# Rescheduling the end of the first layer's GLU product and the start of its output projection: operand preparation, scratch-tile reuse and spacing of the weight-remainder work

A Trainium2 kernel in Tile, reviewed for correctness before it was run.

## The reference

~~~python
import math
import jax, jax.numpy as jnp
from jax import lax
import numpy as np
D_MODEL = 1024
BATCH = 1
SEQ = 1024
DEPTH = 2
CHUNK = 64
N_EVEN = (DEPTH + 1) // 2
N_ODD = DEPTH // 2
EPS = 1e-6
S5_WIDTH = D_MODEL
S5_GROUP = 16
S5_GROUPS = S5_WIDTH // S5_GROUP
S5_STATE = 64
RET_HEADS = 8
RET_DK = D_MODEL // (2 * RET_HEADS)
RET_DV = D_MODEL // RET_HEADS
RET_QK = RET_HEADS * RET_DK
RET_WIDTH = RET_HEADS * RET_DV
ROPE_BASE = 10000.0
AB_IN = 2 * S5_WIDTH + 2 * RET_QK + 2 * RET_WIDTH
AB_MIX = S5_WIDTH + RET_WIDTH
CONV_WIDTH = D_MODEL
CONV_K = 31
C_IN = 3 * CONV_WIDTH
kernel_name = 'hybrid_s5_retention_conformer_conv'
def rmsnorm(x, g):
    xf = x.astype(jnp.float32)
    y = xf * lax.rsqrt(jnp.mean(xf * xf, axis=-1, keepdims=True) + EPS)
    return (y * g.astype(jnp.float32)).astype(x.dtype)
def _complex_affine_combine(e1, e2):
    a1r, a1i, b1r, b1i = e1
    a2r, a2i, b2r, b2i = e2
    ar = a2r * a1r - a2i * a1i
    ai = a2r * a1i + a2i * a1r
    br = a2r * b1r - a2i * b1i + b2r
    bi = a2r * b1i + a2i * b1r + b2i
    return ar, ai, br, bi
def s5_mixer(u, a_re, a_im, log_dt, b_re, b_im, c_re, c_im, d_skip, glu_w, glu_b):
    f32 = jnp.float32
    bsz, seq, _ = u.shape
    n_chunks = seq // CHUNK
    uf = u.astype(f32)
    are, aim = a_re.astype(f32), a_im.astype(f32)
    dt = jnp.exp(log_dt.astype(f32))[:, None]
    mag = jnp.exp(are * dt)
    lb_re = mag * jnp.cos(aim * dt)
    lb_im = mag * jnp.sin(aim * dt)
    nr, ni = lb_re - 1.0, lb_im
    den = are * are + aim * aim
    coef_re = (nr * are + ni * aim) / den
    coef_im = (ni * are - nr * aim) / den
    bre, bim = b_re.astype(f32), b_im.astype(f32)
    bb_re = coef_re[..., None] * bre - coef_im[..., None] * bim
    bb_im = coef_re[..., None] * bim + coef_im[..., None] * bre
    cre, cim = c_re.astype(f32), c_im.astype(f32)
    dsk = d_skip.astype(f32).reshape(S5_GROUPS, S5_GROUP)
    a_r = jnp.broadcast_to(lb_re, (CHUNK, 1, S5_GROUPS, S5_STATE))
    a_i = jnp.broadcast_to(lb_im, (CHUNK, 1, S5_GROUPS, S5_STATE))
    u_blk = uf.reshape(bsz, n_chunks, CHUNK, S5_GROUPS, S5_GROUP).transpose(1, 2, 0, 3, 4)
    def chunk_step(carry, u_c):
        s_re, s_im = carry
        bu_re = jnp.einsum('tbgh,gnh->tbgn', u_c, bb_re)
        bu_im = jnp.einsum('tbgh,gnh->tbgn', u_c, bb_im)
        pr, pim, zr, zi = lax.associative_scan(
            _complex_affine_combine, (a_r, a_i, bu_re, bu_im), axis=0)
        xr = zr + pr * s_re - pim * s_im
        xi = zi + pr * s_im + pim * s_re
        y = (jnp.einsum('tbgn,ghn->tbgh', xr, cre)
             - jnp.einsum('tbgn,ghn->tbgh', xi, cim)
             + dsk * u_c)
        return (xr[-1], xi[-1]), y
    init = (jnp.zeros((bsz, S5_GROUPS, S5_STATE), f32),
            jnp.zeros((bsz, S5_GROUPS, S5_STATE), f32))
    _, y = lax.scan(chunk_step, init, u_blk)
    y = y.transpose(2, 0, 1, 3, 4).reshape(bsz, seq, S5_WIDTH)
    y = jax.nn.gelu(y)
    y = y * jax.nn.sigmoid(y @ glu_w.astype(f32) + glu_b.astype(f32))
    return y.astype(u.dtype)
def rope(x, positions):
    half = x.shape[-1] // 2
    freqs = ROPE_BASE ** (-jnp.arange(half, dtype=jnp.float32) / half)
    ang = positions.astype(jnp.float32)[:, None] * freqs[None, :]
    cos = jnp.cos(ang)[None, :, None, :]
    sin = jnp.sin(ang)[None, :, None, :]
    x1, x2 = x[..., :half], x[..., half:]
    return jnp.concatenate([x1 * cos - x2 * sin, x1 * sin + x2 * cos], axis=-1)
def retention(q, k, v):
    f32 = jnp.float32
    bsz, seq = q.shape[0], q.shape[1]
    n_chunks = seq // CHUNK
    positions = jnp.arange(seq, dtype=jnp.int32)
    q = rope(q.astype(f32), positions) * (RET_DK ** -0.5)
    k = rope(k.astype(f32), positions)
    v = v.astype(f32)
    log_g = jnp.log(1.0 - 2.0 ** (-5.0 - jnp.arange(RET_HEADS, dtype=f32)))
    idx = jnp.arange(CHUNK, dtype=f32)
    intra = jnp.exp(log_g[:, None, None] * jnp.abs(idx[:, None] - idx[None, :]))
    qc = q.reshape(bsz, n_chunks, CHUNK, RET_HEADS, RET_DK)
    kc = k.reshape(bsz, n_chunks, CHUNK, RET_HEADS, RET_DK)
    vc = v.reshape(bsz, n_chunks, CHUNK, RET_HEADS, RET_DV)
    scores = jnp.einsum('bnihd,bnjhd->bnhij', qc, kc) * intra
    intra_out = jnp.einsum('bnhij,bnjhe->bnihe', scores, vc)
    k_dec = jnp.exp(log_g[None, :] * (CHUNK - 1 - idx)[:, None])
    kv = jnp.einsum('bnjhd,jh,bnjhe->bnhde', kc, k_dec, vc)
    chunk_decay = jnp.exp(log_g * CHUNK)[:, None, None]
    def state_step(s, kv_n):
        return chunk_decay * s + kv_n, s
    _, s_prev = lax.scan(state_step, jnp.zeros((bsz, RET_HEADS, RET_DK, RET_DV), f32),
                         kv.transpose(1, 0, 2, 3, 4))
    s_prev = s_prev.transpose(1, 0, 2, 3, 4)
    q_dec = jnp.exp(log_g[None, :] * (idx + 1.0)[:, None])
    cross = jnp.einsum('bnihd,ih,bnhde->bnihe', qc, q_dec, s_prev)
    out = (intra_out + cross).reshape(bsz, seq, RET_HEADS, RET_DV)
    mu = jnp.mean(out, axis=-1, keepdims=True)
    var = jnp.mean(jnp.square(out - mu), axis=-1, keepdims=True)
    out = (out - mu) * lax.rsqrt(var + EPS)
    return out.reshape(bsz, seq, RET_WIDTH)
def mixer_ab(h, w_in, a_re, a_im, log_dt, b_re, b_im, c_re, c_im, d_skip,
             glu_w, glu_b, w_out):
    bsz, seq, _ = h.shape
    proj = h @ w_in
    cuts = np.cumsum([S5_WIDTH, S5_WIDTH, RET_QK, RET_QK, RET_WIDTH]).tolist()
    u_s5, g_s5, q, k, v, g_ret = jnp.split(proj, cuts, axis=-1)
    y_s5 = s5_mixer(u_s5, a_re, a_im, log_dt, b_re, b_im, c_re, c_im, d_skip, glu_w, glu_b)
    y_s5 = y_s5 * jax.nn.silu(g_s5)
    q = q.reshape(bsz, seq, RET_HEADS, RET_DK)
    k = k.reshape(bsz, seq, RET_HEADS, RET_DK)
    v = v.reshape(bsz, seq, RET_HEADS, RET_DV)
    y_ret = retention(q, k, v).astype(h.dtype) * jax.nn.silu(g_ret)
    return jnp.concatenate([y_s5, y_ret], axis=-1) @ w_out
def mixer_conv(h, w_in, conv_w, conv_b, ln_g, ln_b, w_out):
    proj = h @ w_in
    a, b, g = jnp.split(proj, 3, axis=-1)
    u = a * jax.nn.sigmoid(b)
    u = lax.conv_general_dilated(
        u, conv_w[:, None, :].astype(u.dtype), window_strides=(1,),
        padding=[(CONV_K - 1, 0)], dimension_numbers=('NWC', 'WIO', 'NWC'),
        feature_group_count=CONV_WIDTH) + conv_b
    uf = u.astype(jnp.float32)
    mu = jnp.mean(uf, axis=-1, keepdims=True)
    var = jnp.mean(jnp.square(uf - mu), axis=-1, keepdims=True)
    uf = (uf - mu) * lax.rsqrt(var + EPS) * ln_g.astype(jnp.float32) + ln_b.astype(jnp.float32)
    u = jax.nn.silu(uf).astype(h.dtype) * jax.nn.silu(g)
    return u @ w_out
def setup_inputs(seed: int = 0) -> dict:
    key = jax.random.key(seed)
    ks = jax.random.split(key, 24)
    f32 = jnp.float32
    nrm = lambda k, shape, s: jax.random.normal(k, shape, f32) * s
    G, N, H = S5_GROUPS, S5_STATE, S5_GROUP
    a_re = -0.5 + nrm(ks[4], (N_EVEN, G, N), 0.01)
    a_im = math.pi * jnp.arange(N, dtype=f32)[None, None, :] + nrm(ks[5], (N_EVEN, G, N), 0.01)
    log_dt = jax.random.uniform(ks[6], (N_EVEN, G), f32, math.log(1e-3), math.log(1e-1))
    return {
        'x': nrm(ks[0], (BATCH, SEQ, D_MODEL), 1.0),
        'norm_g': 1.0 + nrm(ks[1], (DEPTH, D_MODEL), 0.01),
        'final_g': 1.0 + nrm(ks[2], (D_MODEL,), 0.01),
        'w_in_ab': nrm(ks[3], (N_EVEN, D_MODEL, AB_IN), D_MODEL ** -0.5),
        's5_a_re': a_re,
        's5_a_im': a_im,
        's5_log_dt': log_dt,
        's5_b_re': nrm(ks[7], (N_EVEN, G, N, H), (2.0 * H) ** -0.5),
        's5_b_im': nrm(ks[8], (N_EVEN, G, N, H), (2.0 * H) ** -0.5),
        's5_c_re': nrm(ks[9], (N_EVEN, G, H, N), (2.0 * N) ** -0.5),
        's5_c_im': nrm(ks[10], (N_EVEN, G, H, N), (2.0 * N) ** -0.5),
        's5_d': nrm(ks[11], (N_EVEN, S5_WIDTH), 1.0),
        's5_glu_w': nrm(ks[12], (N_EVEN, S5_WIDTH, S5_WIDTH), S5_WIDTH ** -0.5),
        's5_glu_b': nrm(ks[13], (N_EVEN, S5_WIDTH), 0.01),
        'w_out_ab': nrm(ks[14], (N_EVEN, AB_MIX, D_MODEL), AB_MIX ** -0.5),
        'w_in_c': nrm(ks[15], (N_ODD, D_MODEL, C_IN), D_MODEL ** -0.5),
        'conv_w': nrm(ks[16], (N_ODD, CONV_K, CONV_WIDTH), CONV_K ** -0.5),
        'conv_b': nrm(ks[17], (N_ODD, CONV_WIDTH), 0.01),
        'conv_ln_g': 1.0 + nrm(ks[18], (N_ODD, CONV_WIDTH), 0.01),
        'conv_ln_b': nrm(ks[19], (N_ODD, CONV_WIDTH), 0.01),
        'w_out_c': nrm(ks[20], (N_ODD, CONV_WIDTH, D_MODEL), CONV_WIDTH ** -0.5),
    }
def reference(x, norm_g, final_g, w_in_ab, s5_a_re, s5_a_im, s5_log_dt, s5_b_re,
              s5_b_im, s5_c_re, s5_c_im, s5_d, s5_glu_w, s5_glu_b, w_out_ab,
              w_in_c, conv_w, conv_b, conv_ln_g, conv_ln_b, w_out_c):
    for layer in range(DEPTH):
        h = rmsnorm(x, norm_g[layer])
        i = layer // 2
        if layer % 2 == 0:
            x = x + mixer_ab(h, w_in_ab[i], s5_a_re[i], s5_a_im[i], s5_log_dt[i],
                             s5_b_re[i], s5_b_im[i], s5_c_re[i], s5_c_im[i], s5_d[i],
                             s5_glu_w[i], s5_glu_b[i], w_out_ab[i])
        else:
            x = x + mixer_conv(h, w_in_c[i], conv_w[i], conv_b[i], conv_ln_g[i],
                               conv_ln_b[i], w_out_c[i])
    return rmsnorm(x, final_g)
_drawn_inputs = setup_inputs
def setup_inputs(seed=0):
    import zlib
    import numpy as np
    out = dict(_drawn_inputs(seed))
    spreads = {}
    factors = {'norm_g': 5.542,
     'final_g': 30.85,
     's5_a_re': 64.0,
     's5_a_im': 50.504,
     's5_log_dt': 51.168,
     's5_b_re': 64.0,
     's5_b_im': 64.0,
     's5_c_re': 64.0,
     's5_c_im': 64.0,
     's5_glu_b': 8.0,
     'conv_b': 8.0,
     'conv_ln_g': 49.534,
     'conv_ln_b': 47.93}
    for name, (base, spread) in spreads.items():
        noise = np.random.default_rng([zlib.crc32(name.encode()), seed]).standard_normal(out[name].shape)
        drawn = base * np.exp(spread * noise) if base else spread * noise
        out[name] = __import__('jax').numpy.asarray(drawn.astype(out[name].dtype))
    for name, factor in factors.items():
        out[name] = (out[name] * factor).astype(out[name].dtype)
    return out
~~~

## The kernel before

This version passed the check below.

Parts that the change does not touch are left out, as marked.

~~~python
import math
from contextlib import ExitStack, nullcontext, contextmanager
from itertools import chain, islice
import numpy as np
import concourse.bass as bass
import concourse.tile as tile
from concourse import mybir
from concourse.masks import make_identity
F32 = mybir.dt.float32
F32R = mybir.dt.float32r
I32 = mybir.dt.int32
AF = mybir.ActivationFunctionType
ALU = mybir.AluOpType
PSUM = bass.MemoryType.PSUM
DRAM = bass.MemoryType.DRAM
P = 128
D = 1024
T = 1024
KB = 8
HALF = 512
NH = 8
EPS = 1e-6
CONV_K = 31
MAGIC = 12582912.0
N0, HOLD = 5, 1
WARM = 14
WAIT = 8
IDLE = 5
TWICE = ("wo", "cb", "ca", "cg")
LO_V = {f"g{i}" for i in range(1, 10)} | {"u4", "u5", "u6"}
G0 = 3
TP = 6
LOWS = 24
AHEAD = (0, 1, 2)
P_ORDER = ([(1, nb) for nb in range(4)] + [(2, nb) for nb in range(4)] +
           [(i, nb) for i in (6, 7) for nb in range(4)] + [(4, nb) for nb in range(4)])
V_ORDER = (1, 2, 6, 7, 3, 4, 5)
G_ORDER = ((1, 0), (2, 0), (1, 1), (2, 1)) + tuple((i, j) for i in (6, 7, 4, 5, 3) for j in range(2))
# ... lines 39 to 45 left out
class Trunk:
    TAPS = (8, 7)
# ... lines 48 to 50 left out
    def pool(self, name, bufs=1, space=None, stack=None, side=None):
# ... lines 52 to 56 left out
        return (stack or self.ctx).enter_context(self.tc.tile_pool(name=name, bufs=bufs, **kw))
    def bank(self, name, aux=True):
        p = self.ps_aux if aux else self.ps_mm
        return p.tile([P, HALF], F32, name=name, tag="aux" if aux else "mm")
    def vec(self, which, kb):
        return self.vecs[:, which * KB + kb: which * KB + kb + 1]
    def plan(self):
        A = self.A
# ... lines 65 to 95 left out
    def wload(self, src, name):
        if name[0] in "VG" and src is None:
            return self.wload_quarter(name)
        if src is None:
            return self.wload_sums(name)
        key, twice = name[:-2], name[:2] in TWICE and name[:-2] + "_1" in self.wnames
        if twice and key in self.lo_d:
            return self.wload_again(src, name, self.lo_d[key])
# ... lines 104 to 107 left out
        if twice and name.endswith("_0"):
            self.lo_d[key] = self.dram.tile([P, D], F32, name=f"lo_{key}")
            self.nc.sync.dma_start(self.lo_d[key], done[1][:].rearrange("p k n -> p (k n)").bitcast(F32))
        return done
    def wload_again(self, src, name, low):
        nc = self.nc
        wf = self.wp.tile([P, D], F32, name=f"wf_{name}", tag="wf", bufs=3)
        wh = self.wp.tile([P, KB, P], F32R, name=f"wh_{name}", tag="wh", bufs=3)
        fl = "p k n -> p (k n)"
        nc.sync.dma_start(wf[:], src.rearrange(fl))
        nc.scalar.copy(wh[:].rearrange(fl), wf[:])
        if name in ("woc3_1", "woc4_1"):
            tiles = [self.op_tile(self.opA, "A1", f"wl{i}_{name}") for i in range(2)]
            for i, t in enumerate(tiles):
                self.early_low = nc.sync.dma_start(t[:].bitcast(F32), low[:, i * HALF:(i + 1) * HALF])
            return wh, Halves(tiles)
        wl = self.wp.tile([P, KB, P], F32R, name=f"wl_{name}", tag="wl", bufs=3)
# ... lines 125 to 127 left out
    def wload_f32(self, src, name):
        wf = self.wp.tile([P, D], F32, name=f"wf_{name}", tag="wf", bufs=3)
        self.nc.sync.dma_start(wf[:], src if len(src.shape) == 2 else src.rearrange("p k n -> p (k n)"))
        return wf
    def wload_split(self, wf, name, e):
        wh = self.wp.tile([P, KB, P], F32R, name=f"wh_{name}", tag="wh", bufs=3)
        wl = self.wp.tile([P, KB, P], F32R, name=f"wl_{name}", tag="wl", bufs=3)
        fl = "p k n -> p (k n)"
        self.nc.scalar.copy(wh[:].rearrange(fl), wf[:])
        e.tensor_tensor(wl[:].rearrange(fl), wf[:], wh[:].rearrange(fl).bitcast(F32), op=ALU.subtract)
        return wh, wl
    def wload_sums(self, name):
# ... lines 140 to 147 left out
    def quarter_sums(self, pool, g, k, e):
        j, c = k // 2, slice(k % 2 * HALF, (k % 2 + 1) * HALF)
        a, d = [], self.qs_d[g]
        for q, (r, tag) in enumerate(((0, "wa"), (4, "wb"), (6, "wc"), (2, "wd"))):
            a.append(pool.tile([P, HALF], F32, name=f"{g}a{q}_{k}", tag=tag, bufs=2))
            self.nc.sync.dma_start(a[q][:], self.A["w_" + g.lower()][r + j].rearrange("p k n -> p (k n)")[:, c])
        a11, s3, s2, s4 = (t[:] for t in a)
        for i in (7, 6, 3, 5):
            if (i, j) not in d:
                d[i, j] = self.dram.tile([P, D], F32, name=f"{g}s{i}_{j}")
# ... lines 158 to 163 left out
    def input_sums(self, pool, kb):
        nc, a = self.nc, []
        for q, tag in enumerate(("wa", "wb", "wc", "wd")):
            a.append(pool.tile([P, HALF], F32, name=f"xa{q}_{kb}", tag=tag, bufs=2))
            nc.sync.dma_start(a[q][:], self.A["xT"][kb + 4 * (q // 2), :, q % 2 * HALF:(q % 2 + 1) * HALF])
        return kb, [t[:] for t in a]
    def input_sums_made(self, kb, a):
# ... lines 171 to 179 left out
        for i, t in ((2, x22), (3, x12), (4, x21), (1, x11)):
            if i not in self.xt_d:
                self.xt_d[i] = self.dram.tile([4, P, HALF], F32, name=f"xt{i}")
            nc.sync.dma_start(self.xt_d[i][kb], t)
    def weight_low(self, pool, k, tags, bufs, e=None):
# ... lines 185 to 187 left out
        f = pool.tile([P, HALF], F32, name=f"lf_{k}", tag=tags[k % 2][0], bufs=bufs)
        hi = pool.tile([P, HALF], F32R, name=f"lh_{k}", tag=tags[k % 2][1], bufs=bufs)
# ... lines 190 to 192 left out
        if key not in self.lo_d:
            self.lo_d[key] = self.dram.tile([P, D], F32, name=f"lo_{key}")
        self.nc.sync.dma_start(self.lo_d[key][:, c], hi[:].bitcast(F32))
    def weight_sums(self, pool, k):
        nb, c = k // 2, slice(k % 2 * HALF, (k % 2 + 1) * HALF)
        v, a = self.nc.vector, []
        for q, (r, tag) in enumerate(((0, "wa"), (4, "wb"), (12, "wc"), (8, "wd"))):
            a.append(pool.tile([P, HALF], F32, name=f"a{q}_{k}", tag=tag, bufs=2))
            self.nc.sync.dma_start(a[q][:], self.A["w_out"][r + nb].rearrange("p k n -> p (k n)")[:, c])
        a11, s3, s2, s4 = (t[:] for t in a)
        for i in (7, 6, 3, 5):
            if (i, nb) not in self.ws_d:
                self.ws_d[i, nb] = self.dram.tile([P, D], F32, name=f"ws{i}_{nb}")
# ... lines 206 to 211 left out
    def wload_pieces(self, src, name, pieces, lo):
        nc = self.nc
        wf = self.wp.tile([P, D], F32, name=f"wf_{name}", tag="wf", bufs=3)
        wh = self.wp.tile([P, KB, P], F32R, name=f"wh_{name}", tag="wh", bufs=3)
        wl = self.wp.tile([P, KB, P], F32R, name=f"wl_{name}", tag="wl", bufs=3)
        yield wh, wl
        fl = "p k n -> p (k n)"
        for i in range(pieces):
            c = slice(i * D // pieces, (i + 1) * D // pieces)
            nc.sync.dma_start(wf[:, c], src.rearrange(fl)[:, c])
            h = wh[:].rearrange(fl)[:, c]
            nc.scalar.copy(h, wf[:, c])
            lo[i].tensor_tensor(wl[:].rearrange(fl)[:, c], wf[:, c], h.bitcast(F32), op=ALU.subtract)
            yield
    def mm3(self, ps, w, kb, x, start, stop):
# ... lines 227 to 241 left out
    def op_tile(self, pool, tag, name):
        return pool.tile([P, HALF], F32R, name=name, tag=tag)
    def run(self):
# ... lines 245 to 247 left out
        self.wp = self.pool("wp")
        self.opA = self.pool("opA", 16)
        self.dram = self.pool("dram", 1, DRAM)
        self.ident = self.cp.tile([P, P], F32, name="ident")
        make_identity(nc, self.ident)
        self.ones = self.cp.tile([P, P], F32, name="ones")
        nc.vector.memset(self.ones[:], 1.0)
        self.ones_r = self.cp.tile([P, P], F32R, name="ones_r")
        nc.vector.tensor_copy(self.ones_r[:], self.ones[:])
        self.epst = self.cp.tile([P, 1], F32, name="epst")
        nc.vector.memset(self.epst[:], EPS)
        self.warm = self.cp.tile([P, 1], F32, name="warm")
        nc.scalar.copy(self.warm[:], self.ones[:, 0:1])
        dt = lambda n, shape: self.dram.tile(shape, F32, name=n)
# ... lines 262 to 266 left out
        self.yn_d = dt("yn_d", [D, T])
        self.yr_d = dt("yr_d", [D, T])
        self.x1_d = dt("x1_d", [D, T])
        self.ux_d = dt("ux_d", [D, HALF])
# ... lines 271 to 279 left out
    def layer0_front(self, st):
# ... lines 281 to 287 left out
        ssum = ev.tile([P, T], F32, name="ssum")
        self.vecs = self.cp.tile([P, 7 * KB], F32, name="vecs")
        xt = {}
        def squares(kb):
# ... lines 292 to 295 left out
            sq = ev.tile([P, T], F32, name=f"sq_{kb}", tag="sq", bufs=2)
# ... lines 297 to 304 left out
        for kb in range(KB):
# ... lines 306 to 311 left out
            t = xt[kb] = ev.tile([P, T], F32, name=f"x_{kb}", tag="xin", bufs=8)
            g = self.vec(V_NG0, kb)
            for h in range(2):
# ... lines 315 to 320 left out
                elif h == 0:
                    xdma = nc.sync.dma_start(t[:], A["xT"][kb])
                xh = self.op_tile(self.opA, f"A{h}", f"xh_{kb}_{h}")
                xl = self.op_tile(self.opA, f"A{h}", f"xl_{kb}_{h}")
                nc.scalar.mul(xh[:], t[:, c], g)
                xl_ins = nc.vector.scalar_tensor_tensor(xl[:], t[:, c], g, xh[:].bitcast(F32),
                                                        op0=ALU.mult, op1=ALU.subtract)
                xs[h][kb] = (xh, xl)
            if kb == KB - 2:
                split = xl_ins
        with self.tc.issue_after(split.ins):
            for kb in range(KB):
                squares(kb)
# ... lines 334 to 345 left out
        self.R = self.mid.tile([P, T], F32, name="R0")
        self.Rtok = self.mid.tile([P, 8], F32, name="Rtok")
# ... lines 348 to 362 left out
        def u_block(nb):
            ut = uv.tile([P, 8, P], F32, name=f"ut_{nb}", tag="ut", bufs=2)
# ... lines 365 to 375 left out
        def gate_block(nb, w, dst):
            gt = uv.tile([P, T], F32, name=f"gt_{nb}", tag="ut", bufs=2)
# ... lines 378 to 386 left out
        with self.tc.issue_after(xdma.ins), self.tc.issue_after(r_diag.ins):
            zero = ev.tile([P, P], F32, name="zero")
# ... lines 389 to 404 left out
        for nb in range(8, 24):
            B = (nb - 8) // 2
# ... lines 407 to 431 left out
    def square_sum(self, pool, t, nb, h, key, accs):
        nc = self.nc
        tag = "sacc" if nb == 0 else "cs" if (key, nb, h) == ("s1", KB - 1, 0) else "ev"
        sq = pool.tile([P, HALF], F32, name=f"{key}q{nb}_{h}", tag=tag, bufs=3 if tag == "ev" else 1)
# ... lines 436 to 443 left out
    def chained(self, made, last=None):
        for ins in made:
            if last is not None:
                self.tc.add_manual_dep(ins.ins, last.ins.name, mybir.DependencyInfo(
# ... lines 448 to 468 left out
    def spread(self, ps, r4, pool, name, tag="dg", bufs=1):
        nb = r4.shape[1]
        dg = pool.tile([P, 4, P], F32, name=f"{name}_dg", tag=tag, bufs=bufs)[:, :nb, :]
# ... lines 472 to 474 left out
    def rstd(self, parts, pool, name, idle=0, banks=None):
# ... lines 476 to 478 left out
        bank = (lambda nm: banks.tile([P, HALF], F32, name=nm, tag="cn")) if banks else self.bank
# ... lines 480 to 486 left out
        r4 = pool.tile([P, 4], F32, name=f"{name}_r4", tag="r4", bufs=2)[:, :nb]
# ... lines 488 to 492 left out
    def s5_params(self, sp, tp):
# ... lines 494 to 496 left out
        NP = 32
        def t(shape=(NP,), dt=F32, keep=None):
            n_[0] += 1
            if keep:
                return sp.tile([P, *shape], dt, name=keep)
            return tp.tile([P, *shape], dt, name=f"s5t{n_[0]}", tag=f"s5t_{'x'.join(map(str, shape))}_{dt}",
# ... lines 503 to 511 left out
        def load(name, shape, pool=sp):
            q = pool.tile([P, *shape], F32, name=f"s5_{name}")
# ... lines 514 to 516 left out
        are, aim, ldt = prm[:, 0, :], prm[:, 1, :], prm[:, 2, :]
        br, bi = load("s5_br", (NP, 16), tp), load("s5_bi", (NP, 16), tp)
        self.cr, self.nci = load("s5_cr", (NP, 16)), load("s5_ci", (NP, 16))
        self.cbr, self.cbni = load("s5_cbr", (NP, 32)), load("s5_cbi", (NP, 32))
# ... lines 521 to 662 left out
        x2 = [tp.tile([P, 2, NP, 16], F32, name=f"s5bb{i}", tag="sq", bufs=2) for i in range(2)]
# ... lines 664 to 671 left out
    def big(self, name, tag, bufs):
        return self.s5.tile([P, 4, P], F32, name=name, tag=tag, bufs=bufs)
# ... lines 674 to 680 left out
    def s5_tables(self, B):
# ... lines 682 to 694 left out
        W3 = w.tile([P, 2, 4, P], F32, name=f"W3_{B}", tag="W3", bufs=2)
# ... lines 696 to 702 left out
    def s5_states(self, B):
# ... lines 704 to 707 left out
        U = w.tile([P, 8, P], F32, name=f"U_{B}", tag="U", bufs=2)
# ... lines 709 to 717 left out
        V = []
# ... lines 719 to 738 left out
        S = w.tile([P, 2, 4, P], F32, name=f"S_{B}", tag="S", bufs=1)
# ... lines 740 to 755 left out
        Kg = w.tile([P, P], F32, name=f"Kg_{B}", tag="Kg", bufs=1)
# ... lines 757 to 760 left out
        Kt = w.tile([P, P], F32, name=f"Kt_{B}", tag="Kg", bufs=1)
        nc.scalar.copy(Kt[:], kp[:, :P])
        nc.sync.dma_start(self.k_d[B, 112:], Kt[:])
        Wd = w.tile([P, 8, P], F32, name=f"Wd_{B}", tag="yb", bufs=1)
        kd = self.k_d[B]
        nc.sync.dma_start(Wd[:], bass.AP(tensor=kd.tensor, offset=kd.offset, ap=[[P, P], [16 * P, 8], [1, P]]))
        W1 = w.tile([P, 8, P], F32, name=f"W1_{B}", tag="W1", bufs=2)
        nc.scalar.copy(W1[:].rearrange("p g (i h) -> p i g h", i=8), Wd[:].rearrange("p i (g h) -> p i g h", g=8))
        self.s5_back[B] = U, W1, W3, S
    def s5_out(self, B):
        nc = self.nc
        U, W1, W3, S = self.s5_back.pop(B)
        yb = self.s5.tile([P, 8, P], F32, name=f"yb_{B}", tag="yb", bufs=1)
# ... lines 774 to 791 left out
    def y_pass(self, rp, p):
        nc, gp, y = self.nc, self.nc.gpsimd, []
        for cb in (p, p + 4):
            yt = rp.tile([P, 8, P], F32, name=f"yp_{cb}", tag="yp", bufs=2)
            nc.sync.dma_start(yt[:], self.y_d[cb].rearrange("i h g m -> (h g) i m"))
            yn = rp.tile([P, P, 8], F32, name=f"yn_{cb}", tag="ynt", bufs=2)
# ... lines 798 to 801 left out
        t1, t2, t3, t4 = (rp.tile([P, HALF], F32, name=f"yt{i}_{p}", tag=f"yt{i}", bufs=1)[:] for i in (1, 2, 3, 4))
# ... lines 803 to 806 left out
        for i, t in ((2, t2), (3, t3), (4, t4), (1, t1)):
            if i not in self.yt_d:
                self.yt_d[i] = self.dram.tile([4, P, HALF], F32, name=f"yt{i}")
            nc.sync.dma_start(self.yt_d[i][p], t)
    def retention(self, st):
# ... lines 812 to 815 left out
        self.vt = [[(r0 if d else rq).tile([P, 4, HALF], F32, name=f"v{d}_{h}") for h in range(2)] for d in range(2)]
        self.rk = rq.tile([P, 2, T], F32, name="ropek")
        nc.sync.dma_start(self.rk[:], A["rope_k"])
        self.mask = r0.tile([P, NH, P], F32, name="retmask")
        nc.sync.dma_start(self.mask[:], A["ret_mask"])
        self.g128 = r0.tile([P, 4], F32, name="g128")
        nc.sync.dma_start(self.g128[:], A["ret_g128"])
        self.reps = r0.tile([P, NH], F32, name="reteps")
        nc.sync.dma_start(self.reps[:], A["ret_eps"])
        ahead = None
        for pair in range(4):
            cur = list(ahead or self.ret_proj(pair))[-1]
            if pair == 0:
                with ExitStack() as vst:
                    V = self.ret_values(self.pool("vp", 1, stack=vst))
                self.rp = self.pool("ret", 1, stack=st)
                self.kdec = self.rp.tile([P, NH, 64], F32, name="kdec")
# ... lines 833 to 846 left out
    def ret_proj(self, pair):
        nc, A, rp = self.nc, self.A, self.r0
        raws = {}
        def project(nm):
            early = nm == "k" and pair == 0
            w = None if early else self.wnext(f"{nm}{pair}")
            raw = raws[nm] = self.rq.tile([P, T], F32, name=f"{nm}raw_{pair}", tag="raw", bufs=2)
# ... lines 854 to 860 left out
        def turn(nm, behind=None):
            raw, tab = raws[nm], self.rk
            swp = self.rq.tile([P, T], F32, name=f"{nm}swp_{pair}", tag="swp", bufs=2)
            o = rp.tile([P, T], F32, name=f"{nm}rot_{pair}", tag=f"{nm}rot", bufs=1)
# ... lines 865 to 886 left out
    def ret_values(self, vp):
        nc, v = self.nc, self.nc.vector
        vt = self.vt
        def fetch(i, tiles):
            for kb, (a, b) in enumerate(tiles):
                g = self.vec(V_NG0, kb)
                f = vp.tile([P, HALF], F32, name=f"xf{i}{kb}", tag="xf", bufs=4)
# ... lines 894 to 908 left out
        spare = [tuple(vp.tile([P, HALF], F32R, name=f"xt{q}{kb}") for q in "hl") for kb in range(4)]
# ... lines 910 to 939 left out
    def ret_heads(self, pair, K, Q, qadds, V, turned):
        nc, rp = self.nc, self.rp
        v = nc.vector
        kt = rp.tile([P, 8, P], F32, name=f"kt_{pair}", tag="kt", bufs=1)
        for hf in range(2):
# ... lines 945 to 948 left out
            kd = self.kdec[:, 2 * pair:2 * pair + 2, :].rearrange("p h d -> p (h d)")
            self.last_kt = v.tensor_tensor(kt[:, 4 * hf:4 * hf + 4, :], ps[:].rearrange("p (b d) -> p b d", b=4),
                                           kd.unsqueeze(1).broadcast_to([P, 4, P]), op=ALU.mult)
        with self.tc.issue_after(self.last_kt.ins):
            for add in qadds:
                add()
        turned()
        S = rp.tile([P, 8, P], F32, name=f"S_{pair}", tag="S", bufs=1)
# ... lines 957 to 977 left out
        sc = [rp.tile([P, 8, P], F32, name=f"sc{hh}_{pair}", tag=f"sc{hh}", bufs=1) for hh in range(2)]
# ... lines 979 to 989 left out
        if pair == 2:
            self.masked_2 = self.masked[1]
        gts = []
        for hh in range(2):
            h = 2 * pair + hh
            gt = rp.tile([P, T], F32, name=f"grl_{h}", tag="grl", bufs=3)
# ... lines 996 to 999 left out
        for hf in range(2):
# ... lines 1001 to 1016 left out
            for hh in range(2):
                h, ps = 2 * pair + hh, pss[hh]
                st6 = rp.tile([P, 4, 6], F32, name=f"st_{h}_{hf}", tag="bst", bufs=2)
                mv = rp.tile([P, 4, 2], F32, name=f"mv_{h}_{hf}", tag="bmv", bufs=2)
# ... lines 1021 to 1023 left out
                rs = rp.tile([P, 4], F32, name=f"rs_{h}_{hf}", tag="brs", bufs=2)
                self.last_rs = self.rsqrt(rs[:], mv[:, :, 1], eps=self.reps[:, h:h + 1])
                on = rp.tile([P, 4, P], F32, name=f"on_{h}_{hf}", tag="on", bufs=3)
# ... lines 1027 to 1031 left out
            for hb in ((), (0, 1))[hf]:
                for hh in (1, 0):
                    tp = self.bank(f"rt{hb}_{2 * pair + hh}")
                    last_ro = self.chained((nc.tensor.transpose(tp[:, b4 * P:(b4 + 1) * P], todo[hb][hh][:, b4, :],
                                                                self.ident[:]) for b4 in (3, 2, 1, 0)), last_ro)
                    c = slice(hb * HALF, (hb + 1) * HALF)
                    v.tensor_tensor(gts[hh][:, c], tp[:], gts[hh][:, c], op=ALU.mult)
        for hh in range(2):
            h = 2 * pair + hh
            nc.sync.dma_start(self.yr_d[h * P:(h + 1) * P], gts[hh][:])
    def split(self, src, hi, lo, eng, behind=None):
        self.nc.scalar.copy(hi[:], src)
        with self.tc.issue_after(behind.ins) if behind else nullcontext():
            eng.tensor_tensor(lo[:], src, hi[:].bitcast(F32), op=ALU.subtract)
    def layer0_back_and_layer1(self, st):
        nc, A = self.nc, self.A
        v, gp = nc.vector, nc.gpsimd
        lp = self.lp
        opB = self.pool("opB", 16, stack=st)
        self.ps_aux = self.pool("ps_aux1", 1, PSUM, stack=st)
        ps_cv = self.pool("ps_cv", 2, PSUM, stack=st)
        hs = lambda h: slice(h * HALF, (h + 1) * HALF)
        rows = lambda k: slice(k * P, (k + 1) * P)
        def quarter(name, srcs, h, tag, behind=None, e=v):
            res = []
            for kb, src in enumerate(srcs):
                if tag == "wf":
                    if kb % 2 == 0:
                        f2 = self.wp.tile([P, 2, HALF], F32, name=f"{name}f{kb}", tag="wf", bufs=3)
                    f = f2[:, kb % 2, :]
                else:
                    f = lp.tile([P, HALF], F32, name=f"{name}f{kb}", tag="tp", bufs=TP)[:]
                nc.sync.dma_start(f, src)
                a, b = (self.op_tile(self.opA, f"A{h}", f"{name}{q}{kb}") for q in "hl")
                self.split(f, a, b, e, behind)
                res.append((a, b))
            return res
        def y_quarter(k, h, *at):
            return quarter(f"y{k + 1}{h + 1}", [self.yn_d[rows(4 * k + kb), hs(h)] for kb in range(4)], *at)
        def t_quarter(i, *at):
            return quarter(f"yt{i}", [self.yt_d[i][kb] for kb in range(4)], *at)
        hgb = self.cp.tile([P, KB], F32, name="hgb")
        v.tensor_scalar(hgb[:], self.vecs[:, V_GLUB * KB:(V_GLUB + 1) * KB], 0.5, None, op0=ALU.mult)
        yq = {1: y_quarter(0, 0, 0, "wf", self.masked_2), 2: y_quarter(1, 0, 0, "wf", self.masked_2)}
        ys0, sg0, t2f, t3f = {}, {}, {}, {}
        left = iter(range(LOWS, 32))
        def lows(n):
            for k in islice(left, n):
                self.weight_low(lp, k, (("u", "u"), ("u", "u")), 5, gp)
        SIDE, FREE = ("cs", "pilot", "cq", "sq"), ("xs", "xs", "sacc", "dg")
        def kept_tile(name, tag):
            return lp.tile([P, HALF], F32, name=name, tag=tag, bufs=2 if tag == "xs" else 1)
        def part(i, b, w, ps, start=False, stop=False):
            wh, wl = (t[:].rearrange("p (a k) n -> p a k n", a=2)[:, b % 2] for t in w)
            for k, (xh, xl) in enumerate(yq[i]):
                for m, (l, r) in enumerate(((wh, xh), (wh, xl), (wl, xh))):
                    self.last_mm = nc.tensor.matmul(ps, l[:, k, :], r[:], start=start and k == m == 0,
                                                    stop=stop and k == 3 and m == 2, skip_group_check=True)
        def gated(nb, h, src, sg):
            yg = lp.tile([P, HALF], F32, name=f"yg{nb}_{h}", tag="ld", bufs=2)
            nc.sync.dma_start(yg[:], self.gs_d[rows(nb), hs(h)])
            yn = lp.tile([P, HALF], F32, name=f"yn{nb}_{h}", tag="ev", bufs=3)
            nc.sync.dma_start(yn[:], self.yn_d[rows(nb), hs(h)])
            gp.tensor_tensor(yg[:], yg[:], yn[:], op=ALU.mult)
            nc.scalar.activation(sg[:], src, AF.Tanh, scale=0.5, bias=hgb[:, nb:nb + 1])
            end = v.scalar_tensor_tensor(sg[:], sg[:], 1.0, yg[:], op0=ALU.add, op1=ALU.mult)
            if h == 0:
                a, b = (self.op_tile(opB, "B0", f"ys{q}{nb}") for q in "hl")
                nc.scalar.mul(a[:], sg[:], 0.5)
                end = v.scalar_tensor_tensor(b[:], sg[:], 0.5, a[:].bitcast(F32), op0=ALU.mult, op1=ALU.subtract)
                ys0[nb], sg0[nb] = (a, b), sg
                return end
            yr1 = lp.tile([P, HALF], F32, name=f"yr1_{nb}", tag="tp", bufs=TP)
            nc.sync.dma_start(yr1[:], self.yr_d[rows(nb), hs(1)])
            t3f[nb], t2f[nb] = (opB.tile([P, HALF], F32, name=f"{n}_{nb}", tag="B1") for n in ("t3f", "t2f"))
            v.scalar_tensor_tensor(t3f[nb][:], sg[:], -0.5, yr1[:], op0=ALU.mult, op1=ALU.add)
            return v.scalar_tensor_tensor(t2f[nb][:], sg0.pop(nb)[:], 0.5, t3f[nb][:], op0=ALU.mult, op1=ALU.add)
        m1, u2, u3 = {}, {}, {}
        for j in range(2):
            bs = (2 * j, 2 * j + 1)
            ps = {b: self.bank(f"mm_glu1_{b}", aux=False) for b in bs}
            w = self.wnext(f"G1_{j}")
            for b in bs:
# ... lines 1115 to 1118 left out
            for b in bs:
                part(2, b, w, ps[b][:], stop=True)
                gated(b, 0, ps[b][:], lp.tile([P, HALF], F32, name=f"sg{b}_0", tag="u", bufs=5))
        yq[6] = t_quarter(2, 1, "tp", self.last_kt, gp)
        yq[7] = t_quarter(3, 1, "tp", self.masked[0])
        ps = [self.bank(f"mm_glu6_{b}", aux=b == 3) for b in range(4)]
        for i in (6, 7, 4):
            if i == 7:
                yq[4] = t_quarter(4, 0, "tp")
                yq[5] = t_quarter(1, 0, "tp", None, gp)
            if i == 4:
                yq[3] = y_quarter(1, 1, 1, "tp", None, gp)
            for j in range(2):
                w = self.wnext(f"G{i}_{j}")
                for b in (2 * j, 2 * j + 1):
                    part(i, b, w, ps[b][:], start=i == 6, stop=i == 4)
                    if i == 6:
                        v.tensor_tensor(ps[b][:], ps[b][:], m1[b][:], op=ALU.add)
                        u2[b] = kept_tile(f"gu2_{b}", FREE[b])
                        nc.scalar.copy(u2[b][:], ps[b][:])
                    elif i == 7:
                        u3[b] = kept_tile(f"gu3_{b}", SIDE[b])
                        nc.scalar.copy(u3[b][:], ps[b][:])
                    else:
                        gated(4 + b, 0, ps[b][:], opB.tile([P, HALF], F32, name=f"sg{4 + b}_0", tag="B1"))
        ps = [ps_cv.tile([P, HALF], F32, name=f"mm_glu5_{b}", tag=("cv", "cn")[b // 2]) for b in range(4)]
        for i in (5, 3):
            for j in range(2):
                w = self.wnext(f"G{i}_{j}")
                for b in (2 * j, 2 * j + 1):
                    part(i, b, w, ps[b][:], start=i == 5, stop=i == 3)
                    nb = b + 4 * (i == 5)
                    t = lp.tile([P, HALF], F32, name=f"sg{nb}_1", tag="tp", bufs=TP)
                    v.tensor_tensor(t[:], ps[b][:], (u3 if i == 5 else u2)[b][:], op=ALU.add)
                    glu_end = gated(nb, 1, t[:], t)
        def operand(name, tag, f):
            a, b = (self.op_tile(opB if tag[0] == "B" else self.opA, tag, f"{name}{q}") for q in "hl")
            self.split(f, a, b, v)
            return a, b
        def yr_load(name, kb, h):
            f = lp.tile([P, HALF], F32, name=f"{name}{kb}", tag="tp", bufs=TP)
            nc.sync.dma_start(f[:], self.yr_d[rows(kb), hs(h)])
            return f
        def x_load(src, name, tag="ld"):
            xt = lp.tile([P, HALF], F32, name=name, tag=tag, bufs=2)
            nc.sync.dma_start(xt[:], src)
            return xt
        hx = [None, None]
        accs, kept = {}, {}
        def x1_done(i, nb, h, ps, xt, x0=None):
            t = lp.tile([P, HALF], F32, name=f"x1_{nb}_{h}", **({"tag": "xs", "bufs": 2} if i == KB - 1 else
# ... lines 1170 to 1173 left out
            if x0 is not None:
                gp.tensor_tensor(t[:], t[:], x0[:], op=ALU.add)
            nc.sync.dma_start(self.x1_d[rows(nb), hs(h)], t[:])
            self.square_sum(lp, t, i, h, "s1", accs)
        def x_tile(nb, h, tag="ld"):
            return x_load(A["xT"][nb, :, hs(h)], f"xr{nb}_{h}", tag)
        def side(name, nb):
            return lp.tile([P, HALF], F32, name=f"{name}{nb}", tag=SIDE[nb], bufs=1)
        def w_out_first():
            nc.scalar.activation(self.warm[:], self.ones[:, 0:1], AF.Sqrt)
            yr0 = [operand(f"yr0{kb}", "A0", yr_load("yr0f", kb, 0)[:]) for kb in range(KB)]
            m1, u2, u3, t2, t3, t4 = {}, {}, {}, None, None, None
            for i, nb in P_ORDER:
                if (i, nb) == (1, 2):
                    t2 = [operand(f"t2{kb}", "A1", t2f[kb][:]) for kb in range(KB)]
                if (i, nb) == (2, 0):
                    t3 = [operand(f"t3{kb}", "B0", t3f[kb][:]) for kb in range(KB)]
                if (i, nb) == (6, 0):
                    t4 = []
                    for kb in range(KB):
                        f = yr_load("yr0g", kb, 0)
                        v.tensor_tensor(f[:], f[:], t2f[kb][:], op=ALU.subtract)
                        t4.append(operand(f"t4{kb}", "A0", f[:]))
                w = self.wnext(f"p{i}_{nb}")
                ps = self.bank(f"mm_w{i}{nb}", aux=False)
                self.gemm(ps[:], w, {1: ys0, 2: yr0, 6: t2, 7: t3, 4: t4}[i])
                if i == 1:
                    m1[nb] = side("m1", nb)
# ... lines 1202 to 1204 left out
                elif i == 6:
                    t = u2[nb] = lp.tile([P, HALF], F32, name=f"u2_{nb}", tag="u", bufs=5)
                    v.tensor_tensor(t[:], ps[:], m1.pop(nb)[:], op=ALU.add)
                elif i == 7:
                    t, t2x = lp.tile([P, HALF], F32, name=f"u3_{nb}", tag="u", bufs=5), u2.pop(nb)
                    v.tensor_tensor(t[:], ps[:], t2x[:], op=ALU.add)
                    u3[nb] = side("u3x", nb)
                    gp.tensor_tensor(u3[nb][:], t[:], x_tile(nb + 4, 0, "xs")[:], op=ALU.add)
                    with self.at(100500):
                        for z, r in ((t2x, nb), (t, nb + 4)):
                            gp.tensor_tensor(z[:], z[:], x_tile(r, 1)[:], op=ALU.add)
                            nc.sync.dma_start(self.ux_d[rows(r)], z[:])
                else:
                    x1_done(nb + 4, nb + 4, 0, ps, u3.pop(nb))
                lows(1 if i in (1, 2) else 0)
                if (i, nb) == (6, 3):
                    self.t1 = []
                    for kb in range(KB):
                        f = yr_load("yr1f", kb, 1)
                        v.tensor_tensor(f[:], f[:], t2f[kb][:], op=ALU.subtract)
                        self.t1.append(operand(f"t1{kb}", "A1", f[:]))
                if (i, nb) == (7, 3):
                    self.yr1 = [operand(f"yr1{kb}", "B1", yr_load("yr1g", kb, 1)[:]) for kb in range(KB)]
        def w_out_rest(nb, hold=None, hold3=None):
            w = self.wnext(f"p5_{nb}")
            ps = self.bank(f"mm_w5{nb}", aux=False)
            self.gemm(ps[:], w, self.t1, hold)
            x1_done(2 * nb, nb + 4, 1, ps, x_load(self.ux_d[rows(nb + 4)], f"uxl{nb + 4}"))
            t = lp.tile([P, HALF], F32, name=f"u4_{nb}", tag="dg", bufs=1)
            v.tensor_tensor(t[:], ps[:], x_load(self.ux_d[rows(nb)], f"uxl{nb}")[:], op=ALU.add)
            w = self.wnext(f"p3_{nb}")
            ps = self.bank(f"mm_w3{nb}", aux=False)
            self.gemm(ps[:], w, self.yr1, hold3)
            x1_done(2 * nb + 1, nb, 1, ps, t)
        def h1(h):
            rp = self.rstd(accs[("s1", h)], lp, f"r1_{h}")
            res = []
            for kb in range(KB):
                t = (opB.tile([P, HALF], F32, name=f"x1n{kb}_{h}", tag="B1") if h else
                     lp.tile([P, HALF], F32, name=f"x1n{kb}_{h}", **({"tag": "u", "bufs": 5} if kb < 5 else
                                                                     {"tag": "tp", "bufs": TP})))
                n = t if h else ps_cv.tile([P, HALF], F32, name=f"xn{kb}_{h}", tag="cv")
                if kept[h][0] == kb:
                    t = kept[h][1]
                else:
                    nc.sync.dma_start(t[:], self.x1_d[rows(kb), hs(h)])
                v.tensor_tensor(n[:], t[:], rp[:], op=ALU.mult)
                a, b = (self.op_tile(self.opA, f"A{h}", f"h1{q}{kb}_{h}") for q in "hl")
                g = self.vec(V_NG1, kb)
                nc.scalar.mul(a[:], n[:], g)
# ... lines 1255 to 1257 left out
        PADW = CONV_K - 1
        ub = [[None] * 8 for _ in range(2)]
        tail = lp.tile([P, 8, PADW], F32, name="utail")
        def ab(h):
            for nb in range(8):
# ... lines 1263 to 1266 left out
                sg = lp.tile([P, HALF], F32, name=f"sb{nb}_{h}", tag="ev", bufs=3)
                nc.scalar.activation(sg[:], pb[:], AF.Tanh, scale=0.5)
                wa = self.wnext(f"ca{nb}_{h}")
                pa = self.bank(f"mm_a{nb}_{h}", aux=False)
                self.gemm(pa[:], wa, hx[h])
                u = lp.tile([P, PADW + HALF], F32, name=f"u{nb}_{h}", tag="u", bufs=5)
                if h == 0:
                    gp.memset(u[:, :PADW], 0.0)
                else:
                    nc.scalar.copy(u[:, :PADW], tail[:, nb, :])
                v.scalar_tensor_tensor(u[:, PADW:], sg[:], 1.0, pa[:], op0=ALU.add, op1=ALU.mult)
                if h == 0:
                    nc.scalar.copy(tail[:, nb, :], u[:, HALF:])
                ub[h][nb] = u
        def gates(halves, nbs, hold={}):
            for nb in nbs:
                wg = self.wnext(f"cg{nb}_{halves[0]}")
                for h in halves:
                    pg = self.bank(f"mm_g{nb}_{h}", aux=False)
                    self.gemm(pg[:], wg, hx[h], hold.get(nb) if len(halves) == 1 else None)
                    sg = lp.tile([P, HALF], F32, name=f"sgg{nb}_{h}", tag="ev", bufs=3)
                    nc.scalar.activation(sg[:], pg[:], AF.Silu)
                    nc.sync.dma_start(self.gs_d[rows(nb), hs(h)], sg[:])
        cw = lp.tile([P, 8, CONV_K], F32, name="convw")
        nc.sync.dma_start(cw[:], A["conv_w"])
# ... lines 1292 to 1295 left out
        NT = self.TAPS
        pilot = [None, None]
        def conv(h, n2):
            accs_, outs, us, s0s = [], [], [], []
            late = h == 0 and n2 == 0
            for nb in (n2, n2 + 1):
                u = ub[h][nb]
                with self.at(105000 + 100000 * h + 100 * nb):
                    s0 = lp.tile([P, HALF], F32, name=f"tp{nb}_{h}_0", tag="tp", bufs=TP)
                    nc.scalar.activation(s0[:], u[:, 0:HALF], AF.Identity, scale=cw[:, nb, 0:1],
                                         bias=self.vec(V_CB, nb))
                    for k in range(1, NT[h]):
                        sk = lp.tile([P, HALF], F32, name=f"tp{nb}_{h}_{k}", tag="tp", bufs=TP)
# ... lines 1309 to 1312 left out
                acc = ps_cv.tile([P, HALF], F32, name=f"cv{nb}_{h}", tag="cv")
# ... lines 1314 to 1317 left out
                outs.append(opB.tile([P, HALF], F32, name=f"co{nb}_{h}", tag="B0"))
# ... lines 1319 to 1331 left out
        def conv_pilot(h):
            sm = lp.tile([P, HALF], F32, name=f"cs_{h}", tag="cs", bufs=1)
            gp.tensor_tensor(sm[:], cv[h][0][:], cv[h][1][:], op=ALU.add)
            gp.tensor_tensor(sm[:], sm[:], cv[h][2][:], op=ALU.add)
            sr = lp.tile([P, HALF], F32R, name=f"csr_{h}", tag="pilot", bufs=1)
            gp.tensor_tensor(sr[:], sm[:], cv[h][3][:], op=ALU.add)
            mp = ps_cv.tile([P, HALF], F32, name=f"cm_{h}", tag="cn")
            nc.tensor.matmul(mp[:], self.ones_r[:], sr[:], start=True, stop=True)
            pl = lp.tile([P, HALF], F32, name=f"pilot_{h}", tag="pilot", bufs=1)
            nc.scalar.mul(pl[:], mp[:], 1.0 / (4 * P))
            pilot[h] = pl
        def csquare(h, nb):
            sq = (self.opA.tile([P, HALF], F32, name=f"cvq{nb}_{h}", tag="A1") if h else
                  lp.tile([P, HALF], F32, name=f"cvq{nb}_{h}", tag="sq", bufs=1))
            nc.scalar.activation(sq[:], cv[h][nb][:], AF.Square)
            return sq
        def conv_center(h):
            acc = lp.tile([P, HALF], F32, name=f"cq_{h}", tag="cq", bufs=1)
# ... lines 1350 to 1356 left out
            sm = lp.tile([P, HALF], F32, name=f"cs2_{h}", tag="cs", bufs=1)
# ... lines 1358 to 1367 left out
        def conv_norm(h):
            sm, acc = accs[("cv", h)]
            st = ps_cv.tile([P, HALF], F32, name=f"cst_{h}", tag="cn")
# ... lines 1371 to 1379 left out
            t4 = [lp.tile([P, 4], F32, name=f"cn4_{i}_{h}", tag=f"cn4_{i}", bufs=1) for i in range(4)]
# ... lines 1381 to 1386 left out
            Rp = ps_cv.tile([P, HALF], F32, name=f"cR_{h}", tag="cn")
            self.spread(Rp[:], r4, lp, f"cR_{h}")
            Dp = ps_cv.tile([P, HALF], F32, name=f"cD_{h}", tag="cn")
            self.spread(Dp[:], d4, lp, f"cD_{h}", *(("tp", TP) if h else ("dg", 1)))
            self.norm_mm[h] = self.last_stat, self.last_spread
            R = lp.tile([P, HALF], F32, name=f"RL_{h}", tag="cq", bufs=1)
            dl = lp.tile([P, HALF], F32, name=f"dl_{h}", tag="cs", bufs=1)
            for nb in range(8):
                c = cv[h][nb]
                e1, e = (v, gp) if h == 0 else (gp, gp) if nb in (3, 5, 7) else (v, v)
                z = ps_cv.tile([P, HALF], F32, name=f"zz{nb}_{h}", tag="cv") if e is v else c
# ... lines 1398 to 1403 left out
                g = lp.tile([P, HALF], F32, name=f"gl{nb}_{h}", **({"tag": "tp", "bufs": TP} if h else
                                                                   {"tag": "ld", "bufs": 2}))
                with self.tc.issue_after(self.low_load["ca1"].ins) if h == 0 and nb < 2 else nullcontext():
                    nc.sync.dma_start(g[:], self.gs_d[rows(nb), hs(h)])
                e.tensor_tensor(z[:], g[:], z[:], op=ALU.mult)
                pt = (self.opA, "A1") if h and nb == 7 else (opB, f"B{1 - h}")
                a, b = (self.op_tile(*pt, f"z{q}{nb}_{h}") for q in "hl")
                self.split(z[:], a, b, e)
                zs[h][nb] = (a, b)
        final = [[], []]
        self.norm_mm = {}
        def w_out_c(h, nb, cols, hold=None):
            w = self.wnext(f"woc{nb}_{h}")
            tag, bufs = ("tp", TP) if h and nb > 4 else ("ld", 2)
            xt = lp.tile([P, HALF], F32, name=f"x1l{nb}_{h}", tag=tag, bufs=bufs)
            with self.tc.issue_after(self.early_low.ins) if h and nb > 4 else nullcontext():
                nc.sync.dma_start(xt[:], self.x1_d[rows(nb), hs(h)])
            t = self.opA.tile([P, HALF], F32, name=f"x2_{nb}_{h}", tag=f"A{h}")
            sq = lp.tile([P, HALF], F32, name=f"s2q{nb}_{h}", tag="sacc" if nb == 0 else "ev",
# ... lines 1423 to 1436 left out
        def final_norm(h, c):
            n = c.stop - c.start
            end = h and c.stop == HALF
            R = lp.tile([P, HALF], F32, name=f"RF_{h}_{c.start}", tag="dg", bufs=1)
            rp = self.rstd([final[h][nb][1][:, c] for nb in ((0, KB - 1) if h else (0,))], lp, f"rf_{h}_{c.start}",
                           *((IDLE, ps_cv) if end else ()))
            for nb in range(8):
# ... lines 1444 to 1450 left out
                if n == HALF:
                    e.tensor_tensor(t[:], t[:], (R if e is gp else rp)[:], op=ALU.mult)
                    nc.sync.dma_start(self.out[rows(nb), c0:c0 + n], t[:])
                    continue
                if nb % 2 == 0:
                    o = lp.tile([P, 2, n], F32, name=f"fo{nb}_{c0}", tag="u", bufs=5)
# ... lines 1457 to 1550 left out
def layout(inp):
    inp = {k: np.asarray(v) for k, v in inp.items()}
    f = np.float32
    A = {}
# ... lines 1555 to 1596 left out
def kernel(**inputs):
# ... lines 1598 to 1601 left out
    A = {k: nc.dram_tensor(k, v.shape, F32, kind="ExternalInput").ap() for k, v in arrays.items()}
    out = nc.dram_tensor("outT", (D, T), F32, kind="ExternalOutput").ap()
# ... lines 1604 to 1608 left out
~~~

## The change

The change smooths the hand-over from the seven-product GLU to the `w_out` products. Half of the `yr0` operands are loaded and split while the GLU's last product is still running, and the second-half GLU results are formed in place in the kept partial sums, which frees `tp` slots for those loads. The lo-splits of the second y quarter are queued behind the last `kt` multiply, and the `weight_low` jobs of the first group of `w_out` products move to the second. The arithmetic is meant to stay the same.

~~~diff
--- before.py
+++ after.py
@@ -1071,9 +1071,9 @@
         def t_quarter(i, *at):
             return quarter(f"yt{i}", [self.yt_d[i][kb] for kb in range(4)], *at)
         hgb = self.cp.tile([P, KB], F32, name="hgb")
         v.tensor_scalar(hgb[:], self.vecs[:, V_GLUB * KB:(V_GLUB + 1) * KB], 0.5, None, op0=ALU.mult)
-        yq = {1: y_quarter(0, 0, 0, "wf", self.masked_2), 2: y_quarter(1, 0, 0, "wf", self.masked_2)}
+        yq = {1: y_quarter(0, 0, 0, "wf", self.masked_2), 2: y_quarter(1, 0, 0, "wf", self.last_kt)}
         ys0, sg0, t2f, t3f = {}, {}, {}, {}
         left = iter(range(LOWS, 32))
         def lows(n):
             for k in islice(left, n):
@@ -1105,8 +1105,16 @@
             nc.sync.dma_start(yr1[:], self.yr_d[rows(nb), hs(1)])
             t3f[nb], t2f[nb] = (opB.tile([P, HALF], F32, name=f"{n}_{nb}", tag="B1") for n in ("t3f", "t2f"))
             v.scalar_tensor_tensor(t3f[nb][:], sg[:], -0.5, yr1[:], op0=ALU.mult, op1=ALU.add)
             return v.scalar_tensor_tensor(t2f[nb][:], sg0.pop(nb)[:], 0.5, t3f[nb][:], op0=ALU.mult, op1=ALU.add)
+        def operand(name, tag, f):
+            a, b = (self.op_tile(opB if tag[0] == "B" else self.opA, tag, f"{name}{q}") for q in "hl")
+            self.split(f, a, b, v)
+            return a, b
+        def yr_load(name, kb, h):
+            f = lp.tile([P, HALF], F32, name=f"{name}{kb}", tag="tp", bufs=TP)
+            nc.sync.dma_start(f[:], self.yr_d[rows(kb), hs(h)])
+            return f
         m1, u2, u3 = {}, {}, {}
         for j in range(2):
             bs = (2 * j, 2 * j + 1)
             ps = {b: self.bank(f"mm_glu1_{b}", aux=False) for b in bs}
@@ -1147,19 +1155,13 @@
                 w = self.wnext(f"G{i}_{j}")
                 for b in (2 * j, 2 * j + 1):
                     part(i, b, w, ps[b][:], start=i == 5, stop=i == 3)
                     nb = b + 4 * (i == 5)
-                    t = lp.tile([P, HALF], F32, name=f"sg{nb}_1", tag="tp", bufs=TP)
-                    v.tensor_tensor(t[:], ps[b][:], (u3 if i == 5 else u2)[b][:], op=ALU.add)
+                    t = (u3 if i == 5 else u2)[b]
+                    v.tensor_tensor(t[:], ps[b][:], t[:], op=ALU.add)
                     glu_end = gated(nb, 1, t[:], t)
-        def operand(name, tag, f):
-            a, b = (self.op_tile(opB if tag[0] == "B" else self.opA, tag, f"{name}{q}") for q in "hl")
-            self.split(f, a, b, v)
-            return a, b
-        def yr_load(name, kb, h):
-            f = lp.tile([P, HALF], F32, name=f"{name}{kb}", tag="tp", bufs=TP)
-            nc.sync.dma_start(f[:], self.yr_d[rows(kb), hs(h)])
-            return f
+            if i == 5:
+                yr0 = [operand(f"yr0{kb}", "A0", yr_load("yr0f", kb, 0)[:]) for kb in range(4)]
         def x_load(src, name, tag="ld"):
             xt = lp.tile([P, HALF], F32, name=name, tag=tag, bufs=2)
             nc.sync.dma_start(xt[:], src)
             return xt
@@ -1180,9 +1182,9 @@
         def side(name, nb):
             return lp.tile([P, HALF], F32, name=f"{name}{nb}", tag=SIDE[nb], bufs=1)
         def w_out_first():
             nc.scalar.activation(self.warm[:], self.ones[:, 0:1], AF.Sqrt)
-            yr0 = [operand(f"yr0{kb}", "A0", yr_load("yr0f", kb, 0)[:]) for kb in range(KB)]
+            yr0.extend(operand(f"yr0{kb}", "A0", yr_load("yr0f", kb, 0)[:]) for kb in range(4, KB))
             m1, u2, u3, t2, t3, t4 = {}, {}, {}, None, None, None
             for i, nb in P_ORDER:
                 if (i, nb) == (1, 2):
                     t2 = [operand(f"t2{kb}", "A1", t2f[kb][:]) for kb in range(KB)]
@@ -1215,9 +1217,9 @@
                             gp.tensor_tensor(z[:], z[:], x_tile(r, 1)[:], op=ALU.add)
                             nc.sync.dma_start(self.ux_d[rows(r)], z[:])
                 else:
                     x1_done(nb + 4, nb + 4, 0, ps, u3.pop(nb))
-                lows(1 if i in (1, 2) else 0)
+                lows(2 if i == 2 else 0)
                 if (i, nb) == (6, 3):
                     self.t1 = []
                     for kb in range(KB):
                         f = yr_load("yr1f", kb, 1)
~~~

## The check

The check is the build for the chip, then a run in the instruction-level simulator with its race detector on. The run must end, and the outputs must be finite and agree with the reference within bounds. The ways it can end:

A. it passes
B. a data race: two accesses to the same memory (SBUF, PSUM or DRAM) that nothing orders, a PSUM bank conflict among them
C. a semaphore race: a wait that different increments can meet, or an increment or clear that is not ordered with a wait and can change what the wait sees
D. deadlock or hang: instructions wait on each other for ever, whether the build finds the cycle, the simulator stops, or the run times out
E. NaN or inf turns up in an output or on the way
F. wrong values: finite, but they differ from the reference by more than the check allows
G. a read of memory that was never written or still holds another tile's data, or an access out of bounds
H. the build refuses the kernel: no space, an operand or instruction that the hardware rules do not allow, or a check of the builder such as low-precision accumulation
I. the chip stops the program with an error

## The review, before the run

**In-place partial sums.** `t = (u3 if i == 5 else u2)[b]` followed by `v.tensor_tensor(t[:], ps[b][:], t[:], op=ALU.add)` overwrites a tile that used to be read only.
- Each `u3[b]` is read once, at i=5, and each `u2[b]` once, at i=3. The pair (j, b) visits each b once per i, so no later reader sees the overwritten sum.
- The add has one PSUM input and one SBUF input. That meets the Trainium skill's PSUM page, which allows a VectorE instruction one PSUM tensor input.
- Shape and dtype match the old tile: [P, HALF], F32. `gated(nb, 1, t[:], t)` already ran with source equal to destination.

**Longer lives of the kept tiles.** `u3` holds `cs`, `pilot`, `cq`, `sq` with one slot each. `u2` holds both `xs` slots, `sacc` and `dg`. They now live until `t3f[nb]` has read `sg`.
- The visible next users are `side("m1", nb)`, `x_tile(..., "xs")`, `square_sum` and the `dg` tile in `w_out_rest`. All come after the GLU loop in the code.
- No tile of these tags is requested between the kept write and its final read. The release waits for all accessors, so there is no overwrite and no cycle.

**A0 slots (16).** `yq[4]` and `yq[5]` take 8 each.
- `yr0` for kb 0..3 needs 8 and is written after the j loop at i=5. `yq[4]` had its last read in the earlier i=4 pass and `yq[5]` has just been read.
- Product 3 reads `yq[3]`, which is in A1. The remaining 8 `yr0` tiles fit beside the first 8, and `t4` comes only after the i=2 products have read `yr0`.
- Peak is 16 of 16 with no cycle.

**tp slots (6).** In code order each `yr1` is consumed inside its `gated` call, and each `yr0f` by its split. Removing the `sg{nb}_1` tiles lowers the pressure. A `yr0f` waiting for A0 waits only on product 4 or 5 matmuls, which need no later `tp` tile.

**B1 slots (16).** Four `sg{4+b}_0`, eight tiles at i=5 and eight at i=3 make 20. The first four are released by the `t2f` of nb 4..7 before the last four are needed. This is unchanged.

**Queue edge.** `y_quarter(1, 0, 0, "wf", self.last_kt)` delays VectorE subtractions behind an earlier VectorE instruction.
- `last_kt` is traced in `ret_heads`, before this code, so the edge points backwards.
- The `wf` tiles (3 slots) are held longer, but weights needed before `last_kt` were traced, and got their slots, earlier.
- Data ordering never rested on this edge. `yn_d` and the operands are tracked tiles.

**weight_low count.** The old schedule gave 1 × 8 calls over i in (1, 2). The new one gives 2 × 4 at i=2. `range(LOWS, 32)` has 8 items, so all finish at (2, 3) as before.
- `key in self.lo_d` is decided while tracing, so a `ca`/`cb` load traced between two halves of one key would read unwritten DRAM. The next weights at that point are `p6`, `p7`, `p4`, well ahead of the conv weights.
- Each call uses two of the five `u` slots and drops them. The four `sg{b}_0` tiles in `u` are finished by then.

**Python scope.** `w_out_first` no longer assigns `yr0`, so `yr0.extend(...)` finds the enclosing list. That list is made at i=5, before the call. `operand` and `yr_load` are defined before their first use. The order kb 0..7 is kept, so `gemm` pairs the right operand with each weight block.

**DRAM order.** `yr_d` is a tile of the DRAM pool written in `ret_heads`. The earlier reads get their dependency from tracking, as the `yr1` loads in `gated` do.

**Numerics.** The operations, operands and rounding are the same.

The place that deserves the least trust is the longer hold on single-slot kept tiles and `wf` slots together with the new queue edge. A mistake there would show as a slot deadlock at build.

A 87%, B 2%, C 1%, D 5%, E 1%, F 2%, G 1%, H 1%, I 0%

Forecast: A

## The result

The version passed the check.

## An earlier try

An earlier version of this change deadlocked:

~~~text
DeadlockException: Deadlock detected!
Tile xr6_0_7395 (needed by I-7396, InstDMACopy from kernel.py::1166) is waiting for a slot of tag 'xs' of pool 'l1' (bufs=2); all of that tag's slots are held by xr4_0_7305, xr5_0_7350.
Tile xr1_1_7353 (needed by I-7354, InstDMACopy from kernel.py::1166) is waiting for a slot of tag 'ld' of pool 'l1' (bufs=2); all of that tag's slots are held by xr0_1_7308, xr4_1_7312.
Tile lh_31_7210 (needed by I-7212, InstTensorCopy from kernel.py::191) is waiting for a slot of tag 'u' of pool 'l1' (bufs=5); all of that tag's slots are held by lf_31_7209, u2_0_7088, u2_1_7128, u2_2_7168, u2_3_7207.
Tile mm_w73_7412 (needed by I-7413, InstMatmult from kernel.py::230) is waiting for a slot of tag 'mm' of pool 'ps_mm' (bufs=3); all of that tag's slots are held by mm_w70_7277, mm_w71_7322, mm_w72_7367.
Tile wh_p4_2_7501 (needed by I-7503, InstTensorCopy from kernel.py::136) is waiting for a slot of tag 'wh' of pool 'wp' (bufs=3); all of that tag's slots are held by wh_p4_0_7363, wh_p4_1_7408, wh_p7_3_7318.
[cut]
~~~

From that version to this one:

~~~diff
--- before.py
+++ after.py
@@ -1212,19 +1212,19 @@
                     v.tensor_tensor(t[:], ps[:], t2x[:], op=ALU.add)
                     u3[nb] = side("u3x", nb)
                     gp.tensor_tensor(u3[nb][:], t[:], x_tile(nb + 4, 0, "xs")[:], op=ALU.add)
                     with self.at(100500):
                         for z, r in ((t2x, nb), (t, nb + 4)):
                             gp.tensor_tensor(z[:], z[:], x_tile(r, 1)[:], op=ALU.add)
                             nc.sync.dma_start(self.ux_d[rows(r)], z[:])
                 else:
                     x1_done(nb + 4, nb + 4, 0, ps, u3.pop(nb))
-                lows(1 if i in (2, 6) else 0)
+                lows(2 if i == 2 else 0)
                 if (i, nb) == (6, 3):
                     self.t1 = []
                     for kb in range(KB):
                         f = yr_load("yr1f", kb, 1)
                         v.tensor_tensor(f[:], f[:], t2f[kb][:], op=ALU.subtract)
                         self.t1.append(operand(f"t1{kb}", "A1", f[:]))
                 if (i, nb) == (7, 3):
                     self.yr1 = [operand(f"yr1{kb}", "B1", yr_load("yr1g", kb, 1)[:]) for kb in range(KB)]
         def w_out_rest(nb, hold=None, hold3=None):
~~~

## Which parts matter

Each of these was run through the same check:

- the change without its part at lines 1075 to 1075 (from `yq = {1: y_quarter(0, 0, 0, "wf", self.masked_2), 2: y_quarter(1, 0, 0`) of the kernel before: passed the check

## Why

**The `u` slots decide it.** Tag `u` has five slots. One `weight_low` job takes two of them, `lf_k` and `lh_k`. The tiles `u2_0` to `u2_3` and the `u3` tiles use the same tag.

The printed difference between the deadlocked try and this version is one line: `lows(1 if i in (2, 6) else 0)` became `lows(2 if i == 2 else 0)`. All other parts of the change, including the early `yr0` operands, the in-place sums and the new queue edge, were already in the try.

**Count for the try.** `left` runs over `range(LOWS, 32)`, which is k = 24 to 31. The four i=2 trips took 24 to 27, and the four i=6 trips took 28 to 31.

- Job 31 therefore falls at (6, 3). In code order come `u2_0` at (6, 0), `u2_1`, `u2_2`, `u2_3` at (6, 3), then `lf_31`, then `lh_31`, and only later `u3_0` at (7, 0).
- Four `u2` tiles and `lf_31` fill five slots, so `lh_31` is the sixth. The report names exactly these holders.
- `u2_0` is first read by `v.tensor_tensor(t[:], ps[:], t2x[:], op=ALU.add)` at (7, 0). That add writes `u3_0`, which stands behind `lh_31` in the same tag. The other three `u2` tiles are read later still.
- `lf_31` cannot be dropped before `lh_31` exists, because the stuck instruction is the copy into `lh_31`, taken here to read `lf_31` (that line is left out). So `lh_31` waits for tiles whose readers come behind it.

The held `mm_w70` to `mm_w72`, `xs` and `ld` tiles fit a stall at i=7. The report is cut and does not print `u3_0`; that link comes from the code.

**Count for this version.** Two jobs on each i=2 trip place 24, 25 at (2, 0) and 30, 31 at (2, 3). All eight come before `u2_0` in code order. Later, four `u2` tiles and `u3_0` make five of five, so the first i=7 add can run. Its pair is freed after the `ux_d` stores, which need no later `u` tile. Any job left on trip (6, 3) would again need six.

**In-place sums.** `v.tensor_tensor(t[:], ps[b][:], t[:], op=ALU.add)` overwrites `u3[b]` at i=5 and `u2[b]` at i=3, the only read of each in the printed code. A later read of the same partial sum would have got the gated value and given wrong numbers (not run).

**Early `yr0`.** Its eight A0 tiles follow the i=5 products. By then both `yq[4]` and `yq[5]` have had their last read, so A0's 16 slots suffice. The other eight follow in `w_out_first`, through `yr0.extend(...)` on the enclosing list and in kb order. Building kb 4 to 7 first would pair operands with the wrong weight blocks (not run).

**Queue edge.** The version without the line 1075 part also passed. The pass does not depend on choosing `self.last_kt` over `self.masked_2`; data order rests on the tracked tiles.

**Not settled.** No run separates the in-place sums from the early `yr0`, so whether the second needs the first is open. The old `lows` placement together with the other new parts is not run. The body of `weight_low` is partly left out, and no timings are shown.

## On a chip

The pass covers build, ordering and values in the simulator, not a chip run. Each `gated` result goes through a `Tanh`, which the Trainium skill's page on ScalarE describes as a piecewise cubic with a per-function error budget. Nothing shown says that the simulator evaluates the same tables, so the error margin on a chip is open.

## The review in hindsight

The forecast was right. The step that decided it was the count of `weight_low` jobs: eight items, two on each of four trips, "so all finish at (2, 3) as before". The earlier try shows that this placement separates a pass from a deadlock.

The review left one gap in that area, though what it wrote holds for this version. It wrote "Each call uses two of the five `u` slots and drops them" and checked the pair only against the earlier `sg{b}_0` tiles. It did not set it against `u2_{nb}` and `u3_{nb}`, which use the same tag with `bufs=5`. That count, four `u2` tiles plus two against five slots, would have shown why no job may fall on trip (6, 3) and how little room there is.

It gave the least trust to the kept tiles, the `wf` slots and the queue edge. It did name a slot deadlock at build as the likely form of a mistake, which is the form the earlier try took. The shown runs place the sensitivity in tag `u`; with the new queue edge or the old one the version passes.

## What to carry to other kernels

When background work that uses a shared tag is moved to another loop trip, count that tag at every trip: tiles still held, plus all tiles one job needs at once, against `bufs`. In the earlier try four long-lived tiles and a two-tile job needed six of five slots, and the first reader of a holder wrote a tile of the same tag behind the blocked one. Finish such jobs in code order before the long-lived tiles begin, or check that a holder's last use comes before the waiter.
